# Two-layer encoder: neighbourhood and sliding-window attention, dense FFN, top-2 MoE

A Trainium2 kernel in Tile, and a series of changes to it. Each change is traced through the code, then its result is given.

The kernel keeps 256 tokens of width 1024 in `xt` and runs two mixer layers, a dense FFN after the first and an eight-expert MoE after the second. `load_w` streams each weight block by DMA into a `raw` or `xraw` tile. ScalarE copies the block to `hi`, VectorE writes the remainder to `lo`, and `mm3` issues three matmuls into a PSUM bank. The MoE ranks router logits, builds 0/1 selection matrices with `select`, gathers up to 128 tokens per expert by matmul and scatters results back through `ST`; a `tc.If` block with a `tc.For_i` loop handles experts with more than 128 tokens. Tile derives all semaphores, and slots per tag (`raw`, `hi`, `lo` four each, `xTf` two, `gb` one) order the reuse of buffers.

## The inputs

The reference program's inputs, by name, type and shape:

~~~text
x: float32 [1, 256, 1024]
emb_ln_g: float32 [1024]
emb_ln_b: float32 [1024]
w_in: float32 [2, 1024, 4352]
b_gate: float32 [2, 2048]
na_rpb: float32 [2, 8, 15, 31]
sw_sink: float32 [2, 8]
w_branch_na: float32 [2, 512, 1024]
w_branch_sw: float32 [2, 512, 1024]
w_out: float32 [2, 1024, 1024]
ln1_g: float32 [2, 1024]
ln1_b: float32 [2, 1024]
ffn_w_gate: float32 [1, 1024, 2816]
ffn_w_up: float32 [1, 1024, 2816]
ffn_w_down: float32 [1, 2816, 1024]
moe_router: float32 [1, 1024, 8]
moe_w_gate: float32 [1, 8, 1024, 3584]
moe_w_up: float32 [1, 8, 1024, 3584]
moe_w_down: float32 [1, 8, 3584, 1024]
ln2_g: float32 [2, 1024]
ln2_b: float32 [2, 1024]
~~~

## The kernel

This version passes the check below.

~~~python
import math
from contextlib import ExitStack
import numpy as np
import concourse.bass as bass
import concourse.tile as tile
from concourse import mybir
from concourse.bass import ds
from concourse._compat import with_exitstack
F32 = mybir.dt.float32
F32R = mybir.dt.float32r
BF16 = mybir.dt.bfloat16
I32 = mybir.dt.int32
AF = mybir.ActivationFunctionType
OP = mybir.AluOpType
AX = mybir.AxisListType
S, D, DEPTH = 256, 1024, 2
KC = D // 128
HD = 64
NH = 8
GRID_W, NA_KW = 64, 16
PROJ = 4352
FD, FE, NE = 2816, 3584, 8
ALPHA = (2 * DEPTH) ** 0.25
EPS = 1e-5
NEG = -1e30
RPB_R, RPB_C = 15, 31
SLOTS = 128
C_COS, C_SIN, C_SWM, C_NAM, C_TRI, C_IOTA, C_ID, C_J, C_LOW, C_END = np.cumsum(
    [0, 16, 16, 512, 64, 128, 128, 128, 128, 64]).tolist()
def make_consts():
    c = np.zeros((128, C_END), np.float32)
    inv = np.float32(1.0) / (np.float32(500000.0) ** (np.arange(0, 16, 2, dtype=np.float32) / np.float32(16)))
    ang = np.arange(S, dtype=np.float32)[:, None] * inv[None, :].astype(np.float32)
    c[:, C_COS:C_SIN] = np.cos(ang).reshape(2, 128, 8).transpose(1, 0, 2).reshape(128, 16)
    c[:, C_SIN:C_SWM] = np.sin(ang).reshape(2, 128, 8).transpose(1, 0, 2).reshape(128, 16)
    q = np.arange(S)[:, None]
    k = np.arange(S)[None, :]
    m = np.where(np.abs(q - k) <= 128, 0.0, NEG).astype(np.float32)
    c[:, C_SWM:C_NAM] = m.reshape(2, 128, S).transpose(1, 0, 2).reshape(128, 512)
    qc = GRID_W - 1 - np.arange(128)[:, None] % GRID_W
    kc = np.arange(GRID_W)[None, :]
    st = np.clip(qc - NA_KW // 2, 0, GRID_W - NA_KW)
    c[:, C_NAM:C_TRI] = np.where((kc >= st) & (kc < st + NA_KW), 0.0, NEG)
    p = np.arange(128)
    c[:, C_TRI:C_IOTA] = (p[:, None] < p[None, :])
    c[:, C_IOTA:C_ID] = p[None, :] + 1
    c[:, C_ID:C_J] = np.eye(128)
    c[p, C_J + p + 63 - 2 * (p % 64)] = 1.0
    c[:, C_LOW:C_END] = (np.arange(8)[None, :] < np.arange(8)[:, None]).reshape(1, 64)
    return c
@with_exitstack
def tile_encoder(ctx: ExitStack, tc: tile.TileContext, x_in, emb_g, emb_b, w_in, b_gate, na_rpb, sw_sink,
                 w_bna, w_bsw, w_out, ln1_g, ln1_b, ffn_g, ffn_u, ffn_d, router, moe_g, moe_u, moe_d,
                 ln2_g, ln2_b, pcol_in, consts_in, out):
    nc = tc.nc
    pe, act, dve, pool = nc.tensor, nc.scalar, nc.vector, nc.gpsimd
    cp = ctx.enter_context(tc.tile_pool(name="consts", bufs=1))
    wp = ctx.enter_context(tc.tile_pool(name="weights", bufs=4))
    xp = ctx.enter_context(tc.tile_pool(name="xres", bufs=1))
    sp = ctx.enter_context(tc.tile_pool(name="small", bufs=4))
    pp = ctx.enter_context(tc.tile_pool(name="psum", bufs=4, space=bass.MemoryType.PSUM))
    def mm_bank():
        return pp.tile([128, 512], F32, tag="mm", name="mm")
    def acc_bank(i):
        return pp.tile([128, 512], F32, tag=f"a{i}", name=f"a{i}", bufs=1)
    flip = [0]
    def tr_bank():
        flip[0] ^= 1
        return acc_bank(2 + flip[0])
    def y_bank():
        flip[0] ^= 1
        return acc_bank(flip[0])
    xt = xp.tile([128, 2, D], F32, name="x")
    xsrc = x_in[0].rearrange("(t p) d -> p t d", p=128)
    nc.sync.dma_start(xt[:, 0], xsrc[:, 0])
    act.dma_start(xt[:, 1], xsrc[:, 1])
    cst = cp.tile([128, C_END], F32, name="cst")
    nc.sync.dma_start(cst, consts_in)
    pcol = cp.tile([128, 96], F32, name="pcol")
    act.dma_start(pcol, pcol_in)
    ident = cst[:, C_ID:C_J]
    rev = cst[:, C_J:C_LOW]
    tri = cst[:, C_TRI:C_IOTA]
    iota = cst[:, C_IOTA:C_ID]
    low = cst[:, C_LOW:C_END].rearrange("p (e f) -> p e f", e=NE)
    cos = cst[:, C_COS:C_SIN].rearrange("p (t f) -> p t f", t=2)
    sin = cst[:, C_SIN:C_SWM].rearrange("p (t f) -> p t f", t=2)
    swm = cst[:, C_SWM:C_NAM].rearrange("p (t k) -> p t k", t=2)
    nam = cst[:, C_NAM:C_TRI]
    sinks = cp.tile([128, DEPTH, NH], F32, name="sinks")
    pool.dma_start(sinks, sw_sink.rearrange("l h -> (l h)").partition_broadcast(128))
    revr = cp.tile([128, 128], F32R, name="revr")
    dve.tensor_copy(revr, rev)
    eps = cp.tile([128, 1], F32, name="eps")
    dve.memset(eps, EPS)
    hold = []
    def hold_back(n, a, v):
        hold[:] = [n, a.ins, v.ins]
    extra = []
    turn = [0]
    only_extra = [None]
    def raw_tile(room=None):
        turn[0] += 1
        if room or (room is None and len(extra) > 1 and turn[0] % 8 < 4):
            return extra[0].tile([128, 2048], F32, tag="xraw", name="xraw")
        return wp.tile([128, 2048], F32, tag="raw", name="raw")
    def load_w(src, a, b):
        raw = raw_tile(only_extra[0])[:, :a * b].rearrange("p (a b) -> p a b", a=a)
        nc.sync.dma_start(raw, src)
        hi = wp.tile([128, 2048], F32R, tag="hi", name="hi")[:, :a * b].rearrange("p (a b) -> p a b", a=a)
        lo = wp.tile([128, 2048], F32R, tag="lo", name="lo")[:, :a * b].rearrange("p (a b) -> p a b", a=a)
        behind, after = hold and hold[0] <= 0, hold[1:]
        if hold:
            hold[0] -= 1
            if hold[0] < -8:
                hold.clear()
        with ExitStack() as es:
            if behind:
                es.enter_context(tc.issue_after(after[0]))
            act.activation(hi, raw, AF.Copy)
        with ExitStack() as es:
            if behind:
                es.enter_context(tc.issue_after(after[1]))
            dve.tensor_sub(lo, raw, hi)
        return hi, lo
    def mm3(o, lh, ll, rh, rl, first, last):
        pe.matmul(o, lh, rh, start=first, stop=False)
        pe.matmul(o, lh, rl, start=False, stop=False)
        pe.matmul(o, ll, rh, start=False, stop=last)
    sq = []
    def ln_stats(v):
        st = sp.tile([128, 2, 6], F32, name="bnst")
        mv = sp.tile([128, 2], F32, name="bnmv")
        rs = sp.tile([128, 1], F32, name="bnrs")
        for i in range(2):
            dve.bn_stats(st[:, i], v[:, i * 512:(i + 1) * 512])
        dve.bn_aggr(mv, st)
        sq[:] = [act.activation(rs, mv[:, 1:2], AF.Sqrt, bias=eps)]
        dve.reciprocal(rs, rs)
        return mv[:, 0:1], rs
    def ln_norm(v):
        mean, rs = ln_stats(v)
        return sq[0], dve.tensor_scalar(v, v, mean, rs, op0=OP.subtract, op1=OP.mult)
    def bcast(v):
        g = xp.tile([128, D], F32, tag="gb", name="gb", bufs=1)
        pool.dma_start(g, v.partition_broadcast(128))
        return g
    def ln_apply(x, gsrc, bsrc, eng):
        g = bcast(gsrc)
        for t in range(2):
            eng.tensor_mul(x[:, t], x[:, t], g)
        b = bcast(bsrc)
        for t in range(2):
            eng.tensor_add(x[:, t], x[:, t], b)
    def ln_col(ln, c):
        return pcol[:, ln * 16 + c:ln * 16 + c + 1], pcol[:, ln * 16 + 8 + c:ln * 16 + 9 + c]
    def to_xT(x, ln, full=None):
        if full is None:
            hi = xp.tile([128, KC, S], F32R, tag="xTh", name="xTh")
            lo = xp.tile([128, KC, S], F32R, tag="xTl", name="xTl")
        for c2 in range(KC // 2):
            ps = mm_bank().rearrange("p (c s) -> p c s", c=2)
            for t in range(2):
                for i in range(2):
                    c = 2 * c2 + i
                    pe.transpose(ps[:, i, t * 128:(t + 1) * 128], x[:, t, c * 128:(c + 1) * 128], ident)
            if full is not None:
                f = full[:, 2 * c2:2 * c2 + 2]
            else:
                f = sp.tile([128, 2, S], F32, tag="xTf", name="xTf", bufs=2)
            for i in range(2):
                c = 2 * c2 + i
                g, b = ln_col(ln, c)
                if full is not None and i:
                    dve.tensor_scalar(f[:, i], ps[:, i], g, b, op0=OP.mult, op1=OP.add)
                else:
                    a = act.activation(f[:, i], ps[:, i], AF.Identity, bias=b, scale=g)
            if full is None:
                dve.tensor_copy(hi[:, 2 * c2:2 * c2 + 2], f)
                v = dve.tensor_sub(lo[:, 2 * c2:2 * c2 + 2], f, hi[:, 2 * c2:2 * c2 + 2])
        if full is None:
            hold_back(2, a, v)
            return hi, lo
    def residual(x, accs):
        for t in range(2):
            for n in range(2):
                sl = x[:, t, n * 512:(n + 1) * 512]
                dve.scalar_tensor_tensor(sl, sl, ALPHA, accs[2 * t + n], op0=OP.mult, op1=OP.add)
            a, v = ln_norm(x[:, t])
        hold_back(2, a, v)
    def mixer(l, xh, xl, x, mp, close_attention):
        ap = open_pool("att%d" % l, 1, "right")
        win = w_in[l].rearrange("(c p) n -> p c n", p=128)
        def proj_x(c0, n, evict):
            pss = [mm_bank() for _ in range(2)]
            for kh in range(2):
                wh, wl = load_w(win[:, kh * 4:kh * 4 + 4, c0:c0 + n], 4, n)
                for t in range(2):
                    for k in range(4):
                        c = kh * 4 + k
                        tk = slice(t * 128, (t + 1) * 128)
                        mm3(pss[t][:, :n], xh[:, c, tk], xl[:, c, tk], wh[:, k], wl[:, k], c == 0, c == 7)
            for t in range(2):
                evict(t, pss[t][:, :n])
        def proj_w(c0, evict):
            wh, wl = load_w(win[:, :, c0:c0 + 256], 8, 256)
            ps = mm_bank().rearrange("p (m s) -> p m s", m=2)
            for m in range(2):
                for c in range(KC):
                    cs = slice(m * 128, (m + 1) * 128)
                    mm3(ps[:, m], wh[:, c, cs], wl[:, c, cs], xh[:, c], xl[:, c], c == 0, c == 7)
            evict(ps)
        qksw = ap.tile([128, 2, 10, HD], F32, tag="qksw", name="qksw")
        vsw = ap.tile([128, 2, 2, HD], F32, name="vsw")
        vna = ap.tile([128, 2, NH, HD], F32, name="vna")
        qkT = ap.tile([128, 2, 4, S], F32, tag="qkT", name="qkT")
        qsT = ap.tile([128, 4, S], F32, name="qsT")
        ksT = ap.tile([128, 2, S], F32, name="ksT")
        gl = mp.tile([128, 16, S], F32, name="gl")
        def ev_kv(t, ps):
            act.activation(qksw[:, t, 8:10].rearrange("p h d -> p (h d)"), ps[:, :128], AF.Copy)
            act.activation(vsw[:, t].rearrange("p h d -> p (h d)"), ps[:, 128:256], AF.Copy)
        def ev_q(t, ps):
            act.activation(qksw[:, t, 0:8].rearrange("p h d -> p (h d)"), ps, AF.Copy, scale=0.125)
        proj_x(2048, 256, ev_kv)
        proj_x(1536, 512, ev_q)
        x1, x2 = qksw[:, :, :, 0:8], qksw[:, :, :, 8:16]
        cb = cos[:, :, None, :].to_broadcast([128, 2, 10, 8])
        sb = sin[:, :, None, :].to_broadcast([128, 2, 10, 8])
        rope = ap.tile([128, 3, 2, 10, 8], F32, tag="pt", name="rope", bufs=2)
        ra, rb, rc = (rope[:, i] for i in range(3))
        dve.tensor_mul(ra, x1, cb)
        dve.tensor_mul(rb, x2, sb)
        dve.tensor_mul(rc, x1, sb)
        dve.tensor_sub(x1, ra, rb)
        dve.tensor_mul(ra, x2, cb)
        dve.tensor_add(x2, ra, rc)
        kdup = ap.tile([128, 2, 2, 2, HD], F32, tag="pt", name="kdup", bufs=2)
        for i in range(2):
            dve.tensor_copy(kdup[:, :, :, i], qksw[:, :, 8:10])
        for c2 in range(3):
            ps = tr_bank().rearrange("p (c s) -> p c s", c=2)
            for i in range(2):
                for t in range(2):
                    ts = slice(t * 128, (t + 1) * 128)
                    src = qksw[:, t, 4 * c2 + 2 * i:4 * c2 + 2 * i + 2] if c2 < 2 else kdup[:, t, i]
                    pe.transpose(ps[:, i, ts], src.rearrange("p h d -> p (h d)"), ident)
            act.activation(qsT[:, 2 * c2:2 * c2 + 2] if c2 < 2 else ksT, ps, AF.Copy)
        def attend(c, qT, kT, v, sc, add, sink):
            nm = sp.tile([128, 4], F32, name="nm")
            src = []
            if add is None:
                nbh = ap.tile([128, 2, 2, S], F32R, tag="qksw", name="nbh")
            for i in range(2):
                pr = slice(i * 64, (i + 1) * 64)
                ps = mm_bank().rearrange("p (t s) -> p t s", t=2)
                if add is None:
                    nbl = sp.tile([128, 2, S], F32R, tag="xTf", name="nbl", bufs=2)
                    act.activation(nbh[:, i], sc[:, i], AF.Copy)
                    dve.tensor_sub(nbl, sc[:, i], nbh[:, i])
                    pe.matmul(ps, revr, nbh[:, i], start=True, stop=False)
                    pe.matmul(ps, revr, nbl, start=False, stop=False)
                for qt in range(2):
                    pe.matmul(ps[:, qt], qT[pr, qt * 128:(qt + 1) * 128], kT[pr], start=add is not None,
                              stop=add is not None or qt == 1)
                if add is None:
                    dve.reduce_max(nm[:, 2 * i:2 * i + 2], ps, axis=AX.X)
                    src += [ps[:, 0], ps[:, 1]]
                else:
                    dve.tensor_add(sc[:, i], ps, add)
            sc4 = sc.rearrange("p i t s -> p (i t) s")
            den = sp.tile([128, 4], F32, name="den")
            rec = sp.tile([128, 4], F32, name="rec")
            if add is not None:
                src = [sc4[:, j] for j in range(4)]
                dve.reduce_max(nm, sc4, axis=AX.X)
            if sink is not None:
                sk = sink.to_broadcast([128, 2, 2])
                dve.tensor_tensor(nm.rearrange("p (i t) -> p i t", i=2), nm.rearrange("p (i t) -> p i t", i=2), sk,
                                  op=OP.max)
            dve.tensor_scalar(nm, nm, -1.0, None, op0=OP.mult)
            for j in range(4):
                act.activation(sc4[:, j], src[j], AF.Exp, bias=nm[:, j:j + 1], accum_out=den[:, j:j + 1])
            if sink is not None:
                es = sp.tile([128, 4], F32, name="es")
                dve.tensor_tensor(es.rearrange("p (i t) -> p i t", i=2), nm.rearrange("p (i t) -> p i t", i=2), sk,
                                  op=OP.add)
                act.activation(es, es, AF.Exp)
                dve.tensor_add(den, den, es)
            dve.reciprocal(rec, den)
            dve.tensor_mul(sc4, sc4, rec[:, :, None].to_broadcast([128, 4, S]))
            yb = y_bank()[:, :S]
            pts = []
            for i in range(2):
                ps = tr_bank().rearrange("p (k s) -> p k s", k=2)
                for kc in range(2):
                    for qt in range(2):
                        pe.transpose(ps[:, kc, qt * 128:(qt + 1) * 128], sc[:, i, qt, kc * 128:(kc + 1) * 128], ident)
                pt = ap.tile([128, 2, S], F32, tag="pt", name="pt", bufs=2)
                act.activation(pt, ps, AF.Copy)
                pts.append(pt)
            for kc in range(2):
                for i in range(2):
                    pe.matmul(yb[i * 64:(i + 1) * 64], v(kc, i), pts[i][:, kc], start=kc == 0, stop=kc == 1)
            return yb
        def split_y(yb, yh, yl):
            act.activation(yh, yb, AF.Copy)
            dve.tensor_sub(yl, yb, yh)
        swh = mp.tile([128, 4, S], F32R, name="swh")
        swl = mp.tile([128, 4, S], F32R, name="swl")
        nah = mp.tile([128, 4, S], F32R, name="nah")
        nal = mp.tile([128, 4, S], F32R, name="nal")
        def sw_pair(c):
            sc = ap.tile([128, 2, 2, S], F32, tag="sc", name="sc", bufs=3)
            yb = attend(c, qsT[:, c], ksT[:, c // 2], lambda kc, i: vsw[:, kc, c // 2], sc, swm,
                        sinks[:, l, 2 * c:2 * c + 2, None])
            split_y(yb, swh[:, c], swl[:, c])
        def na_bias(c):
            sc = ap.tile([128, 2, 2, S], F32, tag="sc", name="nb", bufs=3)
            for qt in range(2):
                for r in range(2):
                    for i in range(2):
                        off = ((l * NH + 2 * c + i) * RPB_R + 7 - 2 * qt - r) * RPB_C + 15 - 63
                        src = bass.AP(tensor=na_rpb.tensor, offset=na_rpb.offset + off,
                                      ap=[[1, 64], [RPB_C, 4], [1, 64]])
                        pool.dma_start(sc[r * 64:(r + 1) * 64, i, qt].rearrange("p (k c) -> p k c", k=4), src)
            v = sc.rearrange("p i t (k c) -> p (i t k) c", k=4)
            pool.tensor_add(v, v, nam[:, None, :].to_broadcast([128, 16, 64]))
            return sc
        def na_pair(c, sc):
            yb = attend(c, qkT[:, 0, c], qkT[:, 1, c], lambda kc, i: vna[:, kc, 2 * c + i], sc, None, None)
            split_y(yb, nah[:, c], nal[:, c])
        nbs = {0: na_bias(0), 1: na_bias(1)}
        def ev_vna(t, ps):
            act.activation(vna[:, t].rearrange("p h d -> p (h d)"), ps, AF.Copy)
        sw_pair(0)
        proj_x(1024, 512, ev_vna)
        for c in range(4):
            if c:
                sw_pair(c)
            proj_w(c * 256, lambda ps, c=c: act.activation(
                qkT[:, c // 2, 2 * (c % 2):2 * (c % 2) + 2], ps, AF.Copy, scale=0.125 if c < 2 else 1.0))
        for j in range(8):
            if j % 2 == 0:
                c = j // 2
                na_pair(c, nbs.pop(c))
                if c < 2:
                    nbs[c + 2] = na_bias(c + 2)
            def ev_gate(ps, j=j):
                for m in range(2):
                    act.activation(gl[:, 2 * j + m], ps[:, m], AF.Identity,
                                   bias=pcol[:, 64 + l * 16 + 2 * j + m:65 + l * 16 + 2 * j + m])
            proj_w(2304 + j * 256, ev_gate)
        close_attention(ap)
        for i in range(2):
            sl = gl[:, 8 * i:8 * i + 8]
            act.activation(sl, sl, AF.Sigmoid)
        gl2 = gl.rearrange("p (b m) s -> p b m s", b=2)
        mh = xp.tile([128, KC, S], F32R, tag="xTh", name="mh")
        ml = xp.tile([128, KC, S], F32R, tag="xTl", name="ml")
        for n in range(2):
            ws = [load_w(wb[l].rearrange("(c p) n -> p c n", p=128)[:, :, n * 512:(n + 1) * 512], 4, 512)
                  for wb in (w_bna, w_bsw)]
            for mi in range(4):
                m = n * 4 + mi
                cs = slice(mi * 128, (mi + 1) * 128)
                ps = mm_bank().rearrange("p (b s) -> p b s", b=2)
                for b, (yh, yl) in enumerate(((nah, nal), (swh, swl))):
                    wh, wl = ws[b]
                    for c in range(4):
                        mm3(ps[:, b], wh[:, c, cs], wl[:, c, cs], yh[:, c], yl[:, c], c == 0, c == 3)
                tm = sp.tile([128, 2, S], F32, tag="xTf", name="tm", bufs=2)
                dve.tensor_mul(tm, ps, gl2[:, :, m])
                dve.tensor_add(tm[:, 0], tm[:, 0], tm[:, 1])
                act.activation(mh[:, m], tm[:, 0], AF.Copy)
                dve.tensor_sub(ml[:, m], tm[:, 0], mh[:, m])
        wo = w_out[l].rearrange("(c p) n -> p c n", p=128)
        wos = [[load_w(wo[:, kh * 4:kh * 4 + 4, n * 512:(n + 1) * 512], 4, 512) for kh in range(2)] for n in range(2)]
        accs = [acc_bank(i) for i in range(4)]
        for t in range(2):
            tk = slice(t * 128, (t + 1) * 128)
            for n in range(2):
                for c in range(KC):
                    wh, wl = wos[n][c // 4]
                    mm3(accs[2 * t + n], mh[:, c, tk], ml[:, c, tk], wh[:, c % 4], wl[:, c % 4], c == 0, c == 7)
        residual(x, accs)
    pools = {}
    def open_pool(name, bufs, side):
        es = ExitStack()
        p = es.enter_context(tc.tile_pool(name=name, bufs=bufs, side=side, reuse_waits="tile"))
        pools[name] = es
        return p
    def dense_ffn(x, xh, xl, fp):
        wg = ffn_g[0].rearrange("(c p) n -> p c n", p=128)
        wu = ffn_u[0].rearrange("(c p) n -> p c n", p=128)
        wd = ffn_d[0].rearrange("(c p) n -> p c n", p=128)
        accs = [acc_bank(i) for i in range(4)]
        NJ = FD // 256
        for j in range(NJ):
            gh, gl = load_w(wg[:, :, j * 256:(j + 1) * 256], 8, 256)
            uh, ul = load_w(wu[:, :, j * 256:(j + 1) * 256], 8, 256)
            hh = fp.tile([128, 2, S], F32R, name="hh", bufs=3)
            hl = fp.tile([128, 2, S], F32R, name="hl", bufs=3)
            for m in range(2):
                cs = slice(m * 128, (m + 1) * 128)
                ps = mm_bank().rearrange("p (b s) -> p b s", b=2)
                for b, (wh, wl) in enumerate(((gh, gl), (uh, ul))):
                    for c in range(KC):
                        mm3(ps[:, b], wh[:, c, cs], wl[:, c, cs], xh[:, c], xl[:, c], c == 0, c == 7)
                h = fp.tile([128, S], F32, name="h", bufs=3)
                act.activation(h, ps[:, 0], AF.Silu)
                dve.tensor_mul(h, h, ps[:, 1])
                act.activation(hh[:, m], h, AF.Copy)
                dve.tensor_sub(hl[:, m], h, hh[:, m])
            dh, dl = load_w(wd[:, 2 * j:2 * j + 2], 2, 1024)
            for t in range(2):
                tk = slice(t * 128, (t + 1) * 128)
                for n in range(2):
                    ns = slice(n * 512, (n + 1) * 512)
                    for m in range(2):
                        mm3(accs[2 * t + n], hh[:, m, tk], hl[:, m, tk], dh[:, m, ns], dl[:, m, ns],
                            j == 0 and m == 0, j == NJ - 1 and m == 1)
        residual(x, accs)
    for t in range(2):
        ln_norm(xt[:, t])
    xh, xl = to_xT(xt, 0)
    ln_apply(xt, emb_g, emb_b, pool)
    with tc.tile_pool(name="mix0", bufs=1) as mp:
        mixer(0, xh, xl, xt, mp, lambda ap: pools["att0"].close())
    xh, xl = to_xT(xt, 1)
    ln_apply(xt, ln1_g[0], ln1_b[0], pool)
    with tc.tile_pool(name="ffn0", bufs=1) as fp:
        dense_ffn(xt, xh, xl, fp)
    xh, xl = to_xT(xt, 2)
    ln_apply(xt, ln2_g[0], ln2_b[0], pool)
    def prefetch_room(ap):
        pools["att1"].close()
        extra.append(open_pool("wextra", 4, "right"))
        ctx.push(pools["wextra"])
    with tc.tile_pool(name="mix1", bufs=1, reuse_waits="tile") as mp:
        mixer(1, xh, xl, xt, mp, prefetch_room)
    ep = ctx.enter_context(tc.tile_pool(name="moe", bufs=1, reuse_waits="tile"))
    wr = ep.tile([128, KC, 32], F32, name="wr")
    pool.memset(wr, 0.0)
    pool.dma_start(wr[:, :, 0:NE], router[0].rearrange("(c p) e -> p c e", p=128))
    ones = ep.tile([128, 128], BF16, name="ones")
    pool.memset(ones, 1.0)
    trib = ep.tile([128, 128], BF16, name="trib")
    pool.tensor_copy(trib, tri)
    xth = ep.tile([128, 2, D], F32R, name="xth")
    xtl = ep.tile([128, 2, D], F32R, name="xtl")
    for t in range(2):
        act.activation(xth[:, t], xt[:, t], AF.Copy)
        dve.tensor_sub(xtl[:, t], xt[:, t], xth[:, t])
    xfull = xp.tile([128, KC, S], F32, tag="xTh", name="xfull")
    to_xT(xt, 3, full=xfull)
    ps = mm_bank()
    for c in range(KC):
        r = slice(32 * (c % 4), 32 * (c % 4) + 32)
        pe.matmul(ps[r, :S], wr[:, c], xfull[:, c], start=c < 4, stop=c >= 4)
    lgT = sp.tile([128, S], F32, tag="xTf", name="lgT", bufs=2)
    dve.tensor_copy(lgT, ps[:, :S])
    ps = tr_bank().rearrange("p (t g e) -> p t g e", t=4, g=4)
    for t in range(2):
        pe.transpose(ps[:, t].rearrange("p g e -> p (g e)"), lgT[:, t * 128:(t + 1) * 128], ident)
    lg = ep.tile([128, 2, NE], F32, name="lg")
    dve.tensor_reduce(lg, ps[:, 0:2, :, 0:NE].rearrange("p t g e -> p t e g"), axis=AX.X, op=OP.add)
    gt = sp.tile([128, 2, NE, NE], F32, tag="xTf", name="gt", bufs=2)
    eq = ep.tile([128, 2, NE, NE], F32, name="eq")
    this = lg[:, :, :, None].to_broadcast([128, 2, NE, NE])
    other = lg[:, :, None, :].to_broadcast([128, 2, NE, NE])
    dve.tensor_tensor(eq, other, this, op=OP.is_equal)
    dve.tensor_tensor(gt, other, this, op=OP.is_gt)
    dve.tensor_tensor(eq, eq, low[:, None].to_broadcast([128, 2, NE, NE]), op=OP.mult)
    dve.tensor_add(gt, gt, eq)
    rank = ep.tile([128, 2, NE], F32, name="rank")
    dve.tensor_reduce(rank, gt, axis=AX.X, op=OP.add)
    Ab = ep.tile([128, 2, NE], BF16, name="Ab")
    dve.tensor_scalar(Ab, rank, 1.5, None, op0=OP.is_lt)
    A = ep.tile([128, 2, NE], F32, name="A")
    dve.tensor_scalar(A, rank, 1.5, None, op0=OP.is_lt)
    ps = mm_bank()
    pe.matmul(ps[:, 0:8], trib, Ab[:, 0], start=True, stop=True)
    pe.matmul(ps[:, 8:16], ones, Ab[:, 0], start=True, stop=False)
    pe.matmul(ps[:, 8:16], trib, Ab[:, 1], start=False, stop=True)
    pe.matmul(ps[:, 16:24], ones, Ab[:, 0], start=True, stop=False)
    pe.matmul(ps[:, 16:24], ones, Ab[:, 1], start=False, stop=True)
    pos = ep.tile([128, 2, NE], F32, name="pos")
    dve.scalar_tensor_tensor(pos, ps[:, :16].rearrange("p (t e) -> p t e", t=2), 1.0, A, op0=OP.add, op1=OP.mult)
    cnt_f = ep.tile([128, NE], F32, name="cnt_f")
    act.activation(cnt_f, ps[:, 16:24], AF.Copy)
    def route_weights():
        oh = [ep.tile([128, 2, NE], F32, name=f"oh{i}") for i in range(2)]
        v = [ep.tile([128, 2], F32, name=f"v{i}") for i in range(2)]
        tmp = ep.tile([128, 2, NE], F32, name="rt_tmp")
        for i in range(2):
            dve.tensor_scalar(oh[i], rank, float(i), None, op0=OP.is_equal)
            dve.tensor_mul(tmp, oh[i], lg)
            dve.reduce_sum(v[i], tmp, axis=AX.X)
        w1 = ep.tile([128, 2], F32, name="w1")
        e2 = v[1]
        dve.tensor_sub(e2, v[1], v[0])
        act.activation(e2, e2, AF.Exp)
        dve.tensor_scalar(w1, e2, 1.0, None, op0=OP.add)
        dve.reciprocal(w1, w1)
        dve.tensor_mul(e2, e2, w1)
        comb = ep.tile([128, 2, NE], F32, name="comb")
        dve.tensor_mul(comb, oh[0], w1[:, :, None].to_broadcast([128, 2, NE]))
        dve.tensor_mul(tmp, oh[1], e2[:, :, None].to_broadcast([128, 2, NE]))
        dve.tensor_add(comb, comb, tmp)
        cmax = ep.tile([128, 1], F32, name="cmax")
        dve.reduce_max(cmax, cnt_f, axis=AX.X)
        cmi = ep.tile([128, 1], I32, name="cmi")
        dve.tensor_copy(cmi, cmax)
        return comb, cmi
    def gather(S_sel, n):
        gh = xp.tile([128, KC, 256], F32R, tag="xTh", name="geh")[:, :, :n]
        gl = xp.tile([128, KC, 256], F32R, tag="xTl", name="gel")[:, :, :n]
        for c2 in range(KC // 2):
            cs = slice(2 * c2, 2 * c2 + 2)
            ps = mm_bank().rearrange("p (c s) -> p c s", c=2)[:, :, :n]
            f = sp.tile([128, 2, S], F32, tag="xTf", name="gef", bufs=2)[:, :, :n]
            for i in range(2):
                c = 2 * c2 + i
                for k, src in enumerate((xth, xtl)):
                    for t in range(2):
                        pe.matmul(ps[:, i], src[:, t, c * 128:(c + 1) * 128], S_sel[:, t], start=k + t == 0,
                                  stop=k + t == 2)
                g, b = ln_col(3, c)
                act.activation(f[:, i], ps[:, i], AF.Identity, bias=b, scale=g)
            dve.tensor_copy(gh[:, cs], f)
            dve.tensor_sub(gl[:, cs], f, gh[:, cs])
        return gh, gl
    def select(S_sel, sl, pcols, base):
        for t in range(2):
            if base:
                dve.tensor_scalar(S_sel[:, t, sl], iota, float(base), pcols(t), op0=OP.add, op1=OP.is_equal)
            else:
                dve.tensor_scalar(S_sel[:, t, sl], iota, pcols(t), None, op0=OP.is_equal)
    NJ = FE // 512
    def expert_start(S_sel):
        ST = ep.tile([128, S], F32R, name="ST", bufs=2)
        ps = tr_bank()
        for t in range(2):
            pe.transpose(ps[:, t * 128:(t + 1) * 128], S_sel[:, t].bitcast(F32), ident)
        dve.tensor_copy(ST, ps[:, :S])
        return ST
    def gate_up(wg, wu, gh, gl, j):
        pss = []
        for w in (wg, wu):
            ps = mm_bank()
            for kh in range(2):
                wh, wl = load_w(w[:, kh * 4:kh * 4 + 4, j * 512:(j + 1) * 512], 4, 512)
                for k in range(4):
                    c = kh * 4 + k
                    mm3(ps, gh[:, c], gl[:, c], wh[:, k], wl[:, k], c == 0, c == 7)
            pss.append(ps)
        h = ep.tile([128, 512], F32, name="eh", bufs=2)
        act.activation(h, pss[0], AF.Silu)
        dve.tensor_mul(h, h, pss[1])
        return h
    def h_split(h):
        ps = tr_bank()
        for m in range(4):
            pe.transpose(ps[:, m * 128:(m + 1) * 128], h[:, m * 128:(m + 1) * 128], ident)
        hh = ep.tile([128, 512], F32R, tag="ehh", name="ehh", bufs=3)
        hl = ep.tile([128, 512], F32R, tag="ehl", name="ehl", bufs=3)
        act.activation(hh, ps, AF.Copy)
        dve.tensor_sub(hl, ps, hh)
        return hh, hl
    def down(wd, hh, hl, yb, j):
        for dhf in range(2):
            dh, dl = load_w(wd[:, 4 * j + 2 * dhf:4 * j + 2 * dhf + 2], 2, 1024)
            for k in range(2):
                m = 2 * dhf + k
                ms = slice(m * 128, (m + 1) * 128)
                for n in range(2):
                    ns = slice(n * 512, (n + 1) * 512)
                    mm3(yb[n], hh[:, ms], hl[:, ms], dh[:, k, ns], dl[:, k, ns],
                        j == 0 and m == 0, j == NJ - 1 and m == 3)
    def expert_end(ST, yb, ccols):
        ys = []
        for n in range(2):
            yh = ep.tile([128, 512], F32R, tag="ehh", name="yeh", bufs=3)
            yl = ep.tile([128, 512], F32R, tag="ehl", name="yel", bufs=3)
            act.activation(yh, yb[n], AF.Copy)
            dve.tensor_sub(yl, yb[n], yh)
            ys.append((yh, yl))
        for t in range(2):
            tk = slice(t * 128, (t + 1) * 128)
            for n in range(2):
                ns = slice(n * 512, (n + 1) * 512)
                ps = mm_bank()
                pe.matmul(ps, ST[:, tk], ys[n][0], start=True, stop=False)
                pe.matmul(ps, ST[:, tk], ys[n][1], start=False, stop=True)
                dve.scalar_tensor_tensor(xt[:, t, ns], ps, ccols(t), xt[:, t, ns], op0=OP.mult, op1=OP.add)
    mgv = moe_g[0].rearrange("e (c p) n -> p e c n", p=128)
    muv = moe_u[0].rearrange("e (c p) n -> p e c n", p=128)
    mdv = moe_d[0].rearrange("e (c p) n -> p e c n", p=128)
    def pair_start(pi):
        Sp = ep.tile([128, 2, 256], F32R, name="Sp", bufs=2)
        for i in range(2):
            e = 2 * pi + i
            select(Sp, slice(i * 128, (i + 1) * 128), lambda t: pos[:, t, e:e + 1], 0)
        return Sp, gather(Sp, 256)
    extra.append(True)
    turn[0] = -1
    pair = pair_start(0)
    comb, cmi = route_weights()
    ln_apply(xt, ln1_g[1], ln1_b[1], pool)
    for t in range(2):
        pool.tensor_scalar(xt[:, t], xt[:, t], ALPHA, None, op0=OP.mult)
    late = None
    for e in range(NE):
        Sp, (gh, gl) = pair
        hs = slice(e % 2 * 128, e % 2 * 128 + 128)
        for j in range(NJ):
            h = gate_up(mgv[:, e], muv[:, e], gh[:, :, hs], gl[:, :, hs], j)
            if j == NJ - 1 and e % 2 and e + 1 < NE:
                pair = pair_start(e // 2 + 1)
            if late:
                late()
            if j == 0:
                ST = expert_start(Sp[:, :, hs])
                yb = [acc_bank(n) for n in range(2)]
            def late(e=e, j=j, h=h, ST=ST, yb=yb):
                hh, hl = h_split(h)
                down(mdv[:, e], hh, hl, yb, j)
                if j == NJ - 1:
                    expert_end(ST, yb, lambda t: comb[:, t, e:e + 1])
    late()
    gf = bcast(ln2_g[1])
    bf = raw_tile(False)[:, :D]
    pool.dma_start(bf, ln2_b[1].partition_broadcast(128))
    cnt = nc.values_load(cmi[0:1, 0:1], min_val=0, max_val=S)
    with tc.If(cnt > SLOTS):
        only_extra[0] = True
        with tc.For_i(0, NE, 1) as e:
            pe_col = ep.tile([128, 2, 1], F32, name="pe_col")
            ce_col = ep.tile([128, 2, 1], F32, name="ce_col")
            dve.tensor_copy(pe_col, pos[:, :, ds(e, 1)])
            dve.tensor_copy(ce_col, comb[:, :, ds(e, 1)])
            Sp = ep.tile([128, 2, 256], F32R, name="Sp", bufs=2)
            select(Sp, slice(0, 128), lambda t: pe_col[:, t], SLOTS)
            gh, gl = gather(Sp[:, :, 0:128], 128)
            wg, wu, wd = (w[:, ds(e, 1)].rearrange("p e c n -> p (e c) n") for w in (mgv, muv, mdv))
            ST = expert_start(Sp[:, :, 0:128])
            yb = [acc_bank(n) for n in range(2)]
            for j in range(NJ):
                hh, hl = h_split(gate_up(wg, wu, gh, gl, j))
                down(wd, hh, hl, yb, j)
            expert_end(ST, yb, lambda t: ce_col[:, t])
    ov = out[0].rearrange("(t p) d -> p t d", p=128)
    for t in range(2):
        mean, rs = ln_stats(xt[:, t])
        for n in range(2):
            ns = slice(n * 512, (n + 1) * 512)
            v = xt[:, t, ns]
            dve.scalar_tensor_tensor(v, v, mean, gf[:, ns], op0=OP.subtract, op1=OP.mult)
            dve.scalar_tensor_tensor(v, v, rs, bf[:, ns], op0=OP.mult, op1=OP.add)
            nc.sync.dma_start(ov[:, t, ns], v)
_INS = ["x", "emb_ln_g", "emb_ln_b", "w_in", "b_gate", "na_rpb", "sw_sink", "w_branch_na", "w_branch_sw", "w_out",
        "ln1_g", "ln1_b", "ffn_w_gate", "ffn_w_up", "ffn_w_down", "moe_router", "moe_w_gate", "moe_w_up",
        "moe_w_down", "ln2_g", "ln2_b"]
_OUTS = [((1, S, D), "float32")]
def kernel(**inputs):
    import numpy as _np
    import concourse.bacc as _bacc
    import concourse.tile as _tile
    from concourse import mybir as _mybir
    from concourse.bass_utils import run_bass_kernel_spmd as _run
    nc = _bacc.Bacc("TRN2", target_bir_lowering=False, num_devices=1)
    arrays, args = {}, []
    cols = [inputs["emb_ln_g"], inputs["emb_ln_b"]]
    for w, l in (("ln1", 0), ("ln2", 0), ("ln1", 1)):
        cols += [inputs[w + "_g"][l], inputs[w + "_b"][l]]
    cols += [v for v in inputs["b_gate"]]
    laid = {"consts": make_consts(),
            "pcol": _np.ascontiguousarray(_np.concatenate([_np.asarray(v).reshape(-1, 128) for v in cols]).T)}
    for name in _INS + ["pcol", "consts"]:
        a = laid[name] if name in laid else _np.ascontiguousarray(inputs[name])
        arrays[f"in_{name}_dram"] = a
        args.append(nc.dram_tensor(f"in_{name}_dram", a.shape, _mybir.dt.from_np(a.dtype), kind="ExternalInput").ap())
    for i, (shape, dtype) in enumerate(_OUTS):
        dt = _mybir.dt.from_np(_np.dtype(dtype))
        args.append(nc.dram_tensor(f"out_{i}_dram", shape, dt, kind="ExternalOutput").ap())
    with _tile.TileContext(nc) as tc:
        tile_encoder(tc, *args)
    r = _run(nc, [arrays], core_ids=[0])
    return r.results[0]["out_0_dram"]
~~~

## The check

Each version is built for the chip and then run in the instruction-level simulator with its race detector on. The run must end, and the outputs must be finite and agree with the reference within bounds. A version can fail by a data race (a PSUM bank conflict among them), a semaphore race, a deadlock, NaN or inf, wrong values, a read of memory that it has not written, or a refusal by the build. The simulator fills memory that was never written with NaN and refuses most reads of bytes that still belong to an earlier tile. Tile gives a tile its slot at its first write; tiles of one tag take their slots in the order in which the code first writes them, while other ready work may be reordered; a deadlock over slots is found when the kernel is built.

## Change 1, to the kernel above

~~~diff
--- before.py
+++ after.py
@@ -235,7 +235,7 @@
         dve.tensor_sub(x1, ra, rb)
         dve.tensor_mul(ra, x2, cb)
         dve.tensor_add(x2, ra, rc)
-        kdup = ap.tile([128, 2, 2, 2, HD], F32, tag="pt", name="kdup", bufs=2)
+        kdup = mp.tile([128, 2, 2, 2, HD], F32, tag="pt", name="kdup", bufs=2)
         for i in range(2):
             dve.tensor_copy(kdup[:, :, :, i], qksw[:, :, 8:10])
         for c2 in range(3):
@@ -250,7 +250,7 @@
             nm = sp.tile([128, 4], F32, name="nm")
             src = []
             if add is None:
-                nbh = ap.tile([128, 2, 2, S], F32R, tag="qksw", name="nbh")
+                nbh = mp.tile([128, 2, 2, S], F32R, tag="qksw", name="nbh")
             for i in range(2):
                 pr = slice(i * 64, (i + 1) * 64)
                 ps = mm_bank().rearrange("p (t s) -> p t s", t=2)
@@ -296,7 +296,7 @@
                 for kc in range(2):
                     for qt in range(2):
                         pe.transpose(ps[:, kc, qt * 128:(qt + 1) * 128], sc[:, i, qt, kc * 128:(kc + 1) * 128], ident)
-                pt = ap.tile([128, 2, S], F32, tag="pt", name="pt", bufs=2)
+                pt = mp.tile([128, 2, S], F32, tag="pt", name="pt", bufs=2)
                 act.activation(pt, ps, AF.Copy)
                 pts.append(pt)
             for kc in range(2):
~~~

`kdup`, `nbh` and `pt` are now allocated from `mp`, while `rope` and `qksw` keep their tags in `ap`. Two things are to be checked: whether each of `kdup`, `nbh` and `pt` in `mp` is read to the end before its slot is rewritten, and whether `mp` with its new `pt` and `qksw` slots and `ap` fit together in SBUF beside the other open pools.

`kdup` is read by the transposes of the `c2 == 2` pass, `nbh` by the `nbl` subtraction and `pe.matmul(ps, revr, nbh[:, i], start=True, stop=False)`, and the two `pt` tiles of one `attend` by the four `yb` matmuls. In `mp` the tag `pt` has two slots and `qksw` has one. Each next first write waits for those readers, all of which stand earlier in the code, so the reuse is ordered.

`mp` already held `gl` 16 KiB and `swh`, `swl`, `nah`, `nal` 4 each, 32 in all. It gains `pt` 2 × 2 and `nbh` 4, making 40 KiB. `ap` keeps the tag `qksw` at 5 KiB for the tile `qksw`, and the tag `pt` at 2 × 1.875 for `rope`. With `vsw` 1, `vna` 4, `qkT` 8, `qsT` 4, `ksT` 2 and `sc` 3 × 4 it needs 39.75.

Both pools are open together in `mixer(0, ...)`, beside `consts` 5.59, `weights` 96, `xres` 28 and `small` 5. The Trainium skill (SBUF — State Buffer) gives 208 KiB usable, so 73.41 remain for 79.75. With `mp` placed, `ap` finds 33.41 KiB and the build refuses it.

Verdict: the build refuses it.

Result: the version was refused by the build.

~~~text
ValueError: Not enough space for pool "att0" with 39.75 kb per partition, max_allocated=0 in MemoryType.SB. There was 33.25 kb per partition left
  Pool allocated at kernel.py:390
  line 688, in kernel: tile_encoder(tc, *args)
~~~

## Change 2, to the kernel above

~~~diff
--- before.py
+++ after.py
@@ -458,14 +458,14 @@
     for c in range(KC):
         r = slice(32 * (c % 4), 32 * (c % 4) + 32)
         pe.matmul(ps[r, :S], wr[:, c], xfull[:, c], start=c < 4, stop=c >= 4)
-    lgT = sp.tile([128, S], F32, tag="xTf", name="lgT", bufs=2)
+    lgT = ep.tile([128, S], F32, name="lgT")
     dve.tensor_copy(lgT, ps[:, :S])
     ps = tr_bank().rearrange("p (t g e) -> p t g e", t=4, g=4)
     for t in range(2):
         pe.transpose(ps[:, t].rearrange("p g e -> p (g e)"), lgT[:, t * 128:(t + 1) * 128], ident)
     lg = ep.tile([128, 2, NE], F32, name="lg")
     dve.tensor_reduce(lg, ps[:, 0:2, :, 0:NE].rearrange("p t g e -> p t e g"), axis=AX.X, op=OP.add)
-    gt = sp.tile([128, 2, NE, NE], F32, tag="xTf", name="gt", bufs=2)
+    gt = ep.tile([128, 2, NE, NE], F32, name="gt")
     eq = ep.tile([128, 2, NE, NE], F32, name="eq")
     this = lg[:, :, :, None].to_broadcast([128, 2, NE, NE])
     other = lg[:, :, None, :].to_broadcast([128, 2, NE, NE])
~~~

`lgT` and `gt` both leave the `xTf` tag of `sp` and become tiles of their own in `ep`. Two things are to be checked: whether `ep` can hold both added tiles within the SBUF left by `weights`, `xres`, `small`, `consts` and `wextra`, and whether `gef` in `gather` still gets `xTf` slots in a safe order without those two tiles.

`lgT` as [128, 256] fp32 is 1 KiB per partition, and `gt` as [128, 2, 8, 8] fp32 is 0.5 KiB. Each gets its own tag and slot in `ep`. The rest of `ep` needs 40.78 KiB: 16 for `xth` and `xtl`, 12 for three slots each of `ehh` and `ehl`, 4 for `eh`, 4 for `Sp`, 2 for `ST`, and 2.78 for `wr`, `ones`, `trib`, `eq` and the small routing tiles. The sum is 42.28 KiB.

Of the 224 KiB partition, 16 KiB of DMA scratch leaves 208. `weights` takes 96, `xres` 28, `small` 5, `consts` 5.59 and the four `xraw` slots of `wextra` 32, so 41.41 KiB remain. `small` does not shrink, since `tm`, `nbl` and `gef` still size `xTf` at 2 × 2 KiB. The `moe` pool is 0.87 KiB too large and the build refuses it.

For `gef` the order holds. The tiles ahead of it are now the `tm` tiles of `mixer(1, ...)`, read by the `mh` copy and the `ml` subtraction, and the first `gef` writes wait for these.

Verdict: the build refuses it.

Result: the version was refused by the build.

~~~text
ValueError: Not enough space for pool "moe" with 42.28125 kb per partition, max_allocated=0 in MemoryType.SB. There was 41.25 kb per partition left
  Pool allocated at kernel.py:442
  line 688, in kernel: tile_encoder(tc, *args)
~~~

## Change 3, to the kernel above

~~~diff
--- before.py
+++ after.py
@@ -603,8 +603,6 @@
             e = 2 * pi + i
             select(Sp, slice(i * 128, (i + 1) * 128), lambda t: pos[:, t, e:e + 1], 0)
         return Sp, gather(Sp, 256)
-    extra.append(True)
-    turn[0] = -1
     pair = pair_start(0)
     comb, cmi = route_weights()
     ln_apply(xt, ln1_g[1], ln1_b[1], pool)
@@ -629,12 +627,12 @@
                 if j == NJ - 1:
                     expert_end(ST, yb, lambda t: comb[:, t, e:e + 1])
     late()
-    gf = bcast(ln2_g[1])
-    bf = raw_tile(False)[:, :D]
+    gf = xp.tile([128, D], F32, tag="gb", name="gf", bufs=1)
+    bf = ep.tile([128, D], F32, name="bf")
+    pool.dma_start(gf, ln2_g[1].partition_broadcast(128))
     pool.dma_start(bf, ln2_b[1].partition_broadcast(128))
     cnt = nc.values_load(cmi[0:1, 0:1], min_val=0, max_val=S)
     with tc.If(cnt > SLOTS):
-        only_extra[0] = True
         with tc.For_i(0, NE, 1) as e:
             pe_col = ep.tile([128, 2, 1], F32, name="pe_col")
             ce_col = ep.tile([128, 2, 1], F32, name="ce_col")
~~~

The expert phase stops drawing weight tiles from `wextra`, and `bf` moves from a `raw` slot to its own tile in `ep`. Two things are to be checked: whether `ep` with `bf` added fits in SBUF beside `wextra` as it now stands, and whether every `load_w` inside `tc.For_i` finds a `raw` slot that no tile read after the loop still holds.

`prefetch_room` still runs `extra.append(open_pool("wextra", 4, "right"))`, but it is now the only append, so `len(extra)` stays 1. `only_extra[0]` stays `None`, so the test in `raw_tile` is false on every call and `extra[0].tile` never runs. A pool's slots come from the tags drawn from it, and `wextra` has none, so it takes 0 bytes. `weights` 96 KiB, `xres` 28, `consts` 5.59 and `small` 5 leave 73.41 of 208. `ep` needs 40.78 plus 4 for `bf`, 44.78 KiB, and fits.

The loop body holds 7 × 6 = 42 loads, all from the four `raw` slots. The straight-line loads before it give their slots back after `act.activation(hi, raw, AF.Copy)` and `dve.tensor_sub(lo, raw, hi)`, both outside the block. `bf` no longer holds one of them, so all four are free when the conditional starts.

`gf` does stay live across the block, in the single `gb` slot. Its write waits for the `pool.tensor_add` reads of the preceding `gb` tile, and the body calls neither `bcast` nor `ln_apply`, so nothing inside wants that slot.

Verdict: it passes the check.

Result: the version passed the check.

## Change 4, to the kernel above

~~~diff
--- before.py
+++ after.py
@@ -96,6 +96,7 @@
     hold = []
     def hold_back(n, a, v):
         hold[:] = [n, a.ins, v.ins]
+    splitters = []
     extra = []
     turn = [0]
     only_extra = [None]
@@ -121,7 +122,7 @@
         with ExitStack() as es:
             if behind:
                 es.enter_context(tc.issue_after(after[1]))
-            dve.tensor_sub(lo, raw, hi)
+            (splitters.pop() if splitters else dve).tensor_sub(lo, raw, hi)
         return hi, lo
     def mm3(o, lh, ll, rh, rl, first, last):
         pe.matmul(o, lh, rh, start=first, stop=False)
@@ -451,7 +452,7 @@
     xtl = ep.tile([128, 2, D], F32R, name="xtl")
     for t in range(2):
         act.activation(xth[:, t], xt[:, t], AF.Copy)
-        dve.tensor_sub(xtl[:, t], xt[:, t], xth[:, t])
+        pool.tensor_sub(xtl[:, t], xt[:, t], xth[:, t])
     xfull = xp.tile([128, KC, S], F32, tag="xTh", name="xfull")
     to_xT(xt, 3, full=xfull)
     ps = mm_bank()
@@ -488,7 +489,7 @@
     pos = ep.tile([128, 2, NE], F32, name="pos")
     dve.scalar_tensor_tensor(pos, ps[:, :16].rearrange("p (t e) -> p t e", t=2), 1.0, A, op0=OP.add, op1=OP.mult)
     cnt_f = ep.tile([128, NE], F32, name="cnt_f")
-    act.activation(cnt_f, ps[:, 16:24], AF.Copy)
+    hold_act = [act.activation(cnt_f, ps[:, 16:24], AF.Copy)]
     def route_weights():
         oh = [ep.tile([128, 2, NE], F32, name=f"oh{i}") for i in range(2)]
         v = [ep.tile([128, 2], F32, name=f"v{i}") for i in range(2)]
@@ -500,7 +501,8 @@
         w1 = ep.tile([128, 2], F32, name="w1")
         e2 = v[1]
         dve.tensor_sub(e2, v[1], v[0])
-        act.activation(e2, e2, AF.Exp)
+        with tc.issue_after(hold_act[1].ins):
+            act.activation(e2, e2, AF.Exp)
         dve.tensor_scalar(w1, e2, 1.0, None, op0=OP.add)
         dve.reciprocal(w1, w1)
         dve.tensor_mul(e2, e2, w1)
@@ -527,16 +529,17 @@
                         pe.matmul(ps[:, i], src[:, t, c * 128:(c + 1) * 128], S_sel[:, t], start=k + t == 0,
                                   stop=k + t == 2)
                 g, b = ln_col(3, c)
-                act.activation(f[:, i], ps[:, i], AF.Identity, bias=b, scale=g)
+                a = act.activation(f[:, i], ps[:, i], AF.Identity, bias=b, scale=g)
             dve.tensor_copy(gh[:, cs], f)
             dve.tensor_sub(gl[:, cs], f, gh[:, cs])
-        return gh, gl
+        return gh, gl, a
     def select(S_sel, sl, pcols, base):
         for t in range(2):
             if base:
-                dve.tensor_scalar(S_sel[:, t, sl], iota, float(base), pcols(t), op0=OP.add, op1=OP.is_equal)
+                v = dve.tensor_scalar(S_sel[:, t, sl], iota, float(base), pcols(t), op0=OP.add, op1=OP.is_equal)
             else:
-                dve.tensor_scalar(S_sel[:, t, sl], iota, pcols(t), None, op0=OP.is_equal)
+                v = dve.tensor_scalar(S_sel[:, t, sl], iota, pcols(t), None, op0=OP.is_equal)
+        return v
     NJ = FE // 512
     def expert_start(S_sel):
         ST = ep.tile([128, S], F32R, name="ST", bufs=2)
@@ -601,10 +604,15 @@
         Sp = ep.tile([128, 2, 256], F32R, name="Sp", bufs=2)
         for i in range(2):
             e = 2 * pi + i
-            select(Sp, slice(i * 128, (i + 1) * 128), lambda t: pos[:, t, e:e + 1], 0)
-        return Sp, gather(Sp, 256)
+            v = select(Sp, slice(i * 128, (i + 1) * 128), lambda t: pos[:, t, e:e + 1], 0)
+        gh, gl, a = gather(Sp, 256)
+        if pi == 0:
+            hold.clear()
+            hold_act.append(a)
+        return Sp, (gh, gl)
     extra.append(True)
     turn[0] = -1
+    splitters[:] = [pool, pool, pool, dve]
     pair = pair_start(0)
     comb, cmi = route_weights()
     ln_apply(xt, ln1_g[1], ln1_b[1], pool)
@@ -642,7 +650,7 @@
             dve.tensor_copy(ce_col, comb[:, :, ds(e, 1)])
             Sp = ep.tile([128, 2, 256], F32R, name="Sp", bufs=2)
             select(Sp, slice(0, 128), lambda t: pe_col[:, t], SLOTS)
-            gh, gl = gather(Sp[:, :, 0:128], 128)
+            gh, gl, _ = gather(Sp[:, :, 0:128], 128)
             wg, wu, wd = (w[:, ds(e, 1)].rearrange("p e c n -> p (e c) n") for w in (mgv, muv, mdv))
             ST = expert_start(Sp[:, :, 0:128])
             yb = [acc_bank(n) for n in range(2)]
~~~

GpSimd takes the `xtl` subtraction and three early expert weight splits, `hold` is cleared after the first `gather`, and the `Exp` in `route_weights` is ordered behind that gather's last activation. Two things are to be checked: whether `hold_act[1]` exists and cannot depend on the `Exp` queued behind it, and whether the Pool-written `xtl` and `lo` are complete before their matmuls without a cyclic wait.

`hold_act` starts with the `cnt_f` copy, and `pair_start(0)` appends the last `AF.Identity` of its `gather` before `route_weights()` is called, so `hold_act[1]` exists. That activation reads PSUM sums of `xth`, `xtl` and `Sp`, plus `pcol`. Its `gef` slot waits for the copy and subtraction of the pass two earlier. None of these uses `e2`, `w1`, `tmp` or `comb`, the values that `route_weights` computes behind the `Exp`, so the added edge points backward only. Both callers unpack three values from `gather`, and an empty `hold` makes `behind` false.

`splitters` pops from its end: `dve`, then `pool` three times, for the four loads of the first `gate_up`. Their operands `raw`, `hi` and `lo` lie in SBUF. Tile makes the matmuls wait on the Pool instruction, whose completion the Trainium skill (GPSIMD Engine Reference) places after all eight cores' writes have landed. The same holds for `xtl` before the `gather` matmuls.

The Pool subtractions wait for their sources, `raw` and `hi` or `xt` and `xth`. Those into `lo` also wait for slots last read by the `w_out` matmuls of `mixer(1, ...)`, and those into `xtl` for the accesses of any closed `mix1` tile whose bytes `xtl` reuses. All stand earlier in the code, so no wait closes a circle.

Verdict: it passes the check.

Result: the version passed the check.
